# A change to a kernel

A Trainium2 kernel in Tile. Each change is traced through the code before it is run; then its result is given, and at the end why.

## The inputs

From the reference program:

~~~python
D_MODEL = 1024
BATCH = 1
SEQ = 2048
DEPTH = 1
D_MIX = D_MODEL
D_A = D_MIX // 2
D_B = D_MIX - D_A
CHUNK = 128
H_A = 4
HD_A = D_A // H_A
H_B = 4
HD_B = D_B // H_B
CONV_W = 31
D_FF = 4 * D_MODEL
IN_COLS = 2 * D_A + 2 * D_B
EPS = 1e-6
kernel_name = "hybrid_sgu_conformer_conv_block"
_drawn_inputs = setup_inputs
def setup_inputs(seed: int = 0) -> dict:
    key = jax.random.key(seed)
    ks = jax.random.split(key, 20)
    f32 = jnp.float32
    nrm = lambda k, shape, scale: jax.random.normal(k, shape, f32) * scale
    return {
        "x": jax.random.normal(ks[0], (BATCH, SEQ, D_MODEL), f32),
        "norm1_g": 1.0 + nrm(ks[1], (DEPTH, D_MODEL), 0.05),
        "w_in": nrm(ks[2], (DEPTH, D_MODEL, IN_COLS), D_MODEL ** -0.5),
        "sgu_ln_g": 1.0 + nrm(ks[3], (DEPTH, D_A), 0.05),
        "sgu_ln_b": nrm(ks[4], (DEPTH, D_A), 0.02),
        "sgu_w": nrm(ks[5], (DEPTH, H_A, CHUNK, CHUNK), CHUNK ** -0.5),
        "sgu_b": 1.0 + nrm(ks[6], (DEPTH, H_A, CHUNK), 0.1),
        "conv_w": nrm(ks[7], (DEPTH, CONV_W, D_B), CONV_W ** -0.5),
        "conv_b": nrm(ks[8], (DEPTH, D_B), 0.02),
        "conv_ln_g": 1.0 + nrm(ks[9], (DEPTH, D_B), 0.05),
        "conv_ln_b": nrm(ks[10], (DEPTH, D_B), 0.02),
        "w_out": nrm(ks[11], (DEPTH, D_MIX, D_MODEL), D_MIX ** -0.5),
        "norm2_g": 1.0 + nrm(ks[12], (DEPTH, D_MODEL), 0.05),
        "w_ff1": nrm(ks[13], (DEPTH, D_MODEL, D_FF), D_MODEL ** -0.5),
        "w_ff2": nrm(ks[14], (DEPTH, D_FF, D_MODEL), D_FF ** -0.5),
        "final_g": 1.0 + nrm(ks[15], (D_MODEL,), 0.05),
    }
def setup_inputs(seed=0):
    import zlib
    import numpy as np
    out = dict(_drawn_inputs(seed))
    spreads = {}
    factors = {'sgu_ln_g': 4.247,
     'sgu_ln_b': 24.792,
     'conv_b': 4.045,
     'conv_ln_b': 7.055,
     'conv_ln_g': 3.636,
     'sgu_b': 2.922}
    for name, (base, spread) in spreads.items():
        noise = np.random.default_rng([zlib.crc32(name.encode()), seed]).standard_normal(out[name].shape)
        drawn = base * np.exp(spread * noise) if base else spread * noise
        out[name] = __import__('jax').numpy.asarray(drawn.astype(out[name].dtype))
    for name, factor in factors.items():
        out[name] = (out[name] * factor).astype(out[name].dtype)
    return out
~~~

## The kernel

This version passes the check below.

~~~python
from contextlib import ExitStack
from itertools import chain
import concourse.bass as bass
import concourse.tile as tile
from concourse import mybir
from concourse.masks import make_identity
from concourse._compat import with_exitstack
F32 = mybir.dt.float32
F32R = mybir.dt.float32r
BF16 = mybir.dt.bfloat16
AF = mybir.ActivationFunctionType
ALU = mybir.AluOpType
P = 128
D = 1024
S = 2048
NB = 4
TB = 512
KD = D // P
NF = 32
TAPS = 31
HALO = TAPS - 1
EPS = 1e-6
V_G1, V_G2, V_LNG, V_LNB, V_CB, V_CG, V_CBE = 0, 8, 16, 20, 24, 28, 32
V_FG = 36
V_CW = 44
NV = V_CW + 4 * TAPS
SLOTS = 42
G_SLOTS = 7
T_SLOTS = 10
AHEAD = 3
LAG = 1.5
W2_PACE = (0.3, 0.2, 0.65, 0.5)
SLACK = 2.0
ORDER = (1, 5, 6, 2, 7, 3, 4)
ORDER2 = (1, 2, 5, 6, 7, 3, 4)
GPS_LEAD = [5.0]
class Clock:
    def __init__(self):
        self.time = 0.0
class Clocked:
    def __init__(self, engine, cost, clock=None):
        self.engine, self.cost, self.clock = engine, cost, clock or Clock()
    @property
    def time(self):
        return self.clock.time
    @time.setter
    def time(self, t):
        self.clock.time = t
    def __getattr__(self, name):
        op = getattr(self.engine, name)
        def call(out, *args, **kwargs):
            n = 1
            for d in out.shape[1:]:
                n *= d
            self.time += self.cost(n)
            return op(out, *args, **kwargs)
        return call
@with_exitstack
def hybrid_block_kernel(
    ctx: ExitStack,
    tc: tile.TileContext,
    x: bass.AP,
    xt: bass.AP,
    w_ct: bass.AP,
    w_v: bass.AP,
    w_o: bass.AP,
    w_1: bass.AP,
    w_2: bass.AP,
    sgu_wt: bass.AP,
    sgu_b: bass.AP,
    vecs: bass.AP,
    out: bass.AP,
):
    nc = tc.nc
    dve = Clocked(nc.vector, lambda n: 0.35 if n <= 128 else 0.17 + n / 960.0)
    dcv = Clocked(nc.vector, lambda n: 0.26 + n / 960.0, dve.clock)
    dsb = Clocked(nc.vector, lambda n: 0.22 + n / 512.0 if n <= 512 else n / 640.0, dve.clock)
    gps = Clocked(nc.gpsimd, lambda n: 0.35 + n / 488.0)
    pe = Clocked(nc.tensor, lambda n: 0.0135 + n / 2400.0)
    pe4 = Clocked(nc.tensor, lambda n: 0.0135 + n / 600.0, pe.clock)
    const = ctx.enter_context(tc.tile_pool(name="const", bufs=1))
    small = ctx.enter_context(tc.tile_pool(name="small", bufs=4))
    dram = ctx.enter_context(tc.tile_pool(name="dram", bufs=1, space=bass.MemoryType.DRAM))
    def pool(stack, name, bufs, psum=False):
        return stack.enter_context(tc.tile_pool(
            name=name, bufs=bufs, reuse_waits="tile",
            space=bass.MemoryType.PSUM if psum else bass.MemoryType.SB))
    slots = pool(ctx, "slots", SLOTS)
    gpool = pool(ctx, "gpool", G_SLOTS)
    t2 = pool(ctx, "t2", T_SLOTS)
    wsum = pool(ctx, "wsum", 6)
    banks = {}
    early = ctx.enter_context(ExitStack())
    banks["mm"] = pool(early, "ps_mm", 5, True)
    banks["cv"] = pool(early, "ps_cv", 1, True)
    banks["tp"] = pool(early, "ps_tp", 2, True)
    p_d = dram.tile([2, 4, P, 2, TB], F32, name="p_d")
    x1_d = dram.tile([NB, 4, P, 1024], F32, name="x1_d")
    f_d = [dram.tile([8, 4, P, 2, TB], F32, name=f"f_d{i}") for i in range(2)]
    w2_d = dram.tile([8, 7, 2, P, 2, 512], F32, name="w2_d")
    w1_d = dram.tile([2, 7, P, 2, 512], F32, name="w1_d")
    def slot(name, dtype=F32):
        return slots.tile([P, 1024], dtype, tag="s", name=name)
    def slot2(name):
        return slots.tile([P, 2, 512], F32R, tag="s", name=name)
    def tmp(name, dtype=F32):
        return t2.tile([P, 512], dtype, tag="tmp", name=name)
    def bank(kind, name):
        return banks[kind].tile([P, 512], F32, tag=kind, name=name)
    def mm_tile(name):
        return bank("mm", name)
    def tp_tile(name):
        return bank("tp", name)
    def tiny(name, n=4):
        return small.tile([P, n], F32, tag=f"{name}{n}", name=name)
    def act_pair(name):
        return slot(f"{name}_hi", F32R), slot(f"{name}_lo", F32R)
    def split(src, hi, lo):
        nc.scalar.copy(hi, src)
        rest(src, hi, lo)
    def rest(src, hi, lo):
        n = src.shape[1]
        for e in (gps, dsb):
            e.time = max(e.time, pe.time - 8.0)
        e = gps if gps.time < max(pe.time + GPS_LEAD[0], dsb.time - 2.0) else dsb
        e.tensor_tensor(lo, src, hi.bitcast(F32), op=ALU.subtract)
    def split2(src, name):
        o = slot2(name)
        split(src, o[:, 0, :], o[:, 1, :])
        return o
    def halves(pair):
        return [(pair[0][:, a * 512:a * 512 + 512], pair[1][:, a * 512:a * 512 + 512])
                for a in range(2)]
    def mm3(ps, lhs, rhs, start, stop):
        (lh, ll), (rh, rl) = lhs, rhs
        for n, (a, b) in enumerate(((lh, rh), (lh, rl), (ll, rh))):
            pe.matmul(ps, a, b, start=start and n == 0, stop=stop and n == 2,
                      skip_group_check=True)
    def blk(hl, k):
        sl = slice(k * P, k * P + P)
        return hl[0][:, sl], hl[1][:, sl]
    def col_ap(c):
        return w_ct[c].rearrange("p k c -> p (k c)")
    stage_weights = {
        "g": [col_ap(c) for j in range(4) for c in (12 + j, 8 + j)],
        "v": [w_v[kp].rearrange("p a c -> p (a c)") for kp in range(4)]
        + [col_ap(j) for j in range(4)],
        "o": [w_o[n, a] for n in range(4) for a in range(2)],
    }
    stream = [ap for stage in "vgvgvgovgooo" for ap in stage_weights[stage]]
    raws, loaded = [], []
    taken = [0]
    def load_w(n):
        while len(raws) < min(n, len(stream)):
            raw = slot("raw")
            nc.sync.dma_start(raw, stream[len(raws)])
            raws.append(raw)
    def prefetch(n):
        while len(loaded) < min(n, len(stream)):
            load_w(len(loaded) + 1)
            hi, lo = act_pair("w")
            split(raws[len(loaded)], hi, lo)
            loaded.append((hi, lo))
            load_w(len(loaded) + 1)
    def next_w(ahead=AHEAD):
        prefetch(taken[0] + 1 + ahead)
        taken[0] += 1
        return loaded[taken[0] - 1]
    vec = const.tile([P, NV], F32, name="vec")
    nc.sync.dma_start(vec, vecs)
    ident = const.tile([P, P], F32, name="ident")
    make_identity(nc, ident)
    ones = const.tile([P, P], F32, name="ones")
    nc.vector.memset(ones, 1.0)
    nhalf = const.tile([P, 1], F32, name="nhalf")
    nc.vector.memset(nhalf, -0.5)
    wt = const.tile([P, 4, P], F32, name="wt")
    cbias = const.tile([P, 4, P], F32, name="cbias")
    def v(off, j):
        return vec[:, off + j:off + j + 1]
    def rsqrt(dst, src, mul):
        n = dst.shape[1]
        ve = tiny("ve")
        dve.tensor_scalar(ve[:, :n], src, mul, EPS, op0=ALU.mult, op1=ALU.add)
        nc.gpsimd.tensor_tensor(dst, ve[:, :n], nhalf.to_broadcast([P, n]), op=ALU.pow)
    def centre(mv, rs):
        rsqrt(rs, mv[:, :, 1], 1.0)
        nb = tiny("nb")
        dve.scalar_tensor_tensor(nb, mv[:, :, 0], -1.0, rs, op0=ALU.mult, op1=ALU.mult)
        return nb
    waiting, chains, tails = [], [], []
    def conv_chain(j, g, dst):
        acc = bank("cv", "acc")
        c = None
        for k in range(TAPS):
            cw = V_CW + j * TAPS + k
            w = vec[:, cw:cw + 1]
            if k == 0:
                dcv.tensor_scalar(acc, g[:, 0:TB], w, v(V_CB, j), op0=ALU.mult, op1=ALU.add)
            else:
                if k == TAPS - 1:
                    c = tmp("c")
                dcv.scalar_tensor_tensor(
                    acc if c is None else c, g[:, k:k + TB], w, acc, op0=ALU.mult, op1=ALU.add)
            yield
        tails.append([dve.time + LAG, conv_tail(j, c, dst)])
    def conv_tail(j, c, dst):
        pt = tp_tile("ct")
        st = small.tile([P, 4, 6], F32, tag="st", name="st")
        mv = small.tile([P, 4, 2], F32, tag="mv", name="mv")
        rs = tiny("rs")
        for i in range(4):
            pe4.transpose(pt[:, i * P:(i + 1) * P], c[:, i * P:(i + 1) * P], ident)
        for i in range(4):
            dve.bn_stats(st[:, i, :], pt[:, i * P:(i + 1) * P])
        for i in range(4):
            dve.bn_aggr(mv[:, i, :], st[:, i, :])
        nb = centre(mv, rs)
        yield dve.time + 2 * LAG
        for i in range(4):
            nc.scalar.activation(
                c[:, i * P:(i + 1) * P], pt[:, i * P:(i + 1) * P], AF.Identity,
                scale=rs[:, i:i + 1], bias=nb[:, i:i + 1])
        yield dve.time + LAG
        pb = tp_tile("cb")
        for i in range(4):
            pe4.transpose(pb[:, i * P:(i + 1) * P], c[:, i * P:(i + 1) * P], ident)
        y = dst.place(4 + j, "y")
        nc.scalar.activation(y, pb, AF.Silu, scale=v(V_CG, j), bias=v(V_CBE, j))
        dst.done(4 + j)
        yield None
    def background():
        for t in list(tails):
            if pe.time >= t[0]:
                t[0] = next(t[1])
                if t[0] is None:
                    tails.remove(t)
        while dve.time < pe.time - SLACK:
            while len(chains) < 1 and waiting:
                chains.append(waiting.pop(0))
            if not chains:
                dve.time = max(dve.time, pe.time - SLACK)
                return
            ch = chains.pop(0)
            if next(ch, 0) != 0:
                chains.append(ch)
    class Parts:
        def __init__(self, b):
            self.b, self.at, self.pairs, self.ready = b, [None] * KD, [None] * 4, set()
        def claim(self, *pairs):
            for p in pairs:
                if self.pairs[p] is None:
                    self.pairs[p] = slot("part")
                    for a in range(2):
                        self.at[2 * p + a] = self.pairs[p][:, a * 512:a * 512 + 512]
        def place(self, k, name):
            if self.b < 2:
                self.claim(k // 2)
            else:
                self.at[k] = tmp(name)
            return self.at[k]
        def done(self, k):
            self.ready.add(k)
            if self.b >= 2:
                nc.sync.dma_start(p_d[self.b - 2, k // 2, :, k % 2, :], self.at[k])
        def reload(self):
            for p in range(4):
                while not {2 * p, 2 * p + 1} <= self.ready:
                    yield
                self.claim(p)
                nc.sync.dma_start(
                    self.pairs[p].rearrange("p (a t) -> p a t", a=2), p_d[self.b - 2, p])
                yield
    h = [[] for _ in range(NB)]
    parts = [Parts(b) for b in range(NB)]
    mix = [[] for _ in range(NB)]
    xr = [[] for _ in range(NB)]
    acc = [[] for _ in range(NB)]
    xt1 = [[] for _ in range(NB)]
    r2 = [const.tile([P, 4], F32, name=f"r2_{b}") for b in range(NB)]
    queue = []
    def tick(n=2):
        while n and queue:
            if next(queue[0], 0) == 0:
                queue.pop(0)
            else:
                n -= 1
        background()
    slow = []
    def stage_tick():
        put_off()
        if slow and next(slow[0], 0) == 0:
            slow.pop(0)
        tick()
    def drain(left=0):
        while len(queue) > left:
            if next(queue[0], 0) == 0:
                queue.pop(0)
            elif waiting or chains or tails:
                pe.time += 0.1
                background()
    def norm1(b, r):
        ss = tiny("ss")
        xin = []
        def load(i):
            xin.append(slot("xin"))
            nc.sync.dma_start(xin[i], x[(4 * b + i) * P:(4 * b + i + 1) * P, :])
        load(0)
        for i in range(4):
            if i < 3:
                load(i + 1)
            yield
            junk = t2.tile([P, 1024], BF16, tag="tmp", name="junk")
            nc.scalar.activation(junk, xin[i], AF.Square, accum_out=ss[:, i:i + 1])
        rsqrt(r, ss, 1.0 / D)
    def spread(r, ps):
        dg = tmp("dg")
        n = r.shape[1]
        dsb.tensor_tensor(
            dg.rearrange("p (n t) -> p n t", t=P)[:, :n, :],
            ident.unsqueeze(1).to_broadcast([P, n, P]),
            r.unsqueeze(2).to_broadcast([P, n, P]), op=ALU.mult)
        yield
        pe4.matmul(ps, ones, dg[:, :n * P], start=True, stop=True)
    def make_h(b, h):
        r = tiny("r1")
        yield from norm1(b, r)
        yield
        ps = tp_tile("rbc")
        yield from spread(r, ps)
        hf = []
        def load(k):
            hf.append(tmp("hf"))
            nc.sync.dma_start(hf[k], xt[b, k // 2, :, k % 2, :])
        load(0)
        for k in range(KD):
            if k < KD - 1:
                load(k + 1)
            yield
            if k % 2 == 0:
                pair = halves(act_pair("h"))
            dve.scalar_tensor_tensor(
                hf[k], hf[k], v(V_G1, k), ps, op0=ALU.mult, op1=ALU.mult)
            split(hf[k], *pair[k % 2])
            h.append(pair[k % 2])
    def split_mix(src, mix):
        pair = None
        for k in range(KD):
            if k % 2 == 0:
                pair = halves(act_pair("m"))
            while k not in src.ready:
                yield
            split(src.at[k], *pair[k % 2])
            mix.append(pair[k % 2])
            yield
    def load_resid(b, kp):
        t = slot("xr")
        nc.sync.dma_start(t, xt[b, kp].rearrange("p a t -> p (a t)"))
        xt1[b].append(t)
        xr[b] += [t[:, 0:512], t[:, 512:1024]]
    def load_resids(b):
        for kp in range(4):
            load_resid(b, kp)
            yield
    def square_add(acc, src, last=False):
        sq = tmp("sq")[:, :src.shape[1]]
        nc.scalar.activation(sq, src, AF.Square)
        if not acc or last:
            acc.append(sq)
        else:
            gps.tensor_tensor(acc[0], acc[0], sq, op=ALU.add)
    def feature_sums(acc, n):
        pc = tp_tile("ssum")
        for i in range(n):
            for k, sq in enumerate(acc):
                pe4.matmul(pc[:, i:i + 1], sq[:, i * P:(i + 1) * P], ones[:, 0:1],
                           start=k == 0, stop=k == len(acc) - 1)
        return pc[:, :n]
    def columns(h, name):
        w = next_w()
        ps = mm_tile(name)
        for k in range(KD):
            mm3(ps, blk(w, k), h[k], k == 0, k == KD - 1)
        return ps
    halo = [None] * 4
    def stage_g(b, h, dst, late, r_rows=None):
        if b < 2:
            dst.claim(2, 3)
        for j in range(4):
            pg = columns(h, "pg")
            sg = tmp("sg")
            if r_rows is None:
                nc.scalar.activation(sg, pg, AF.Sigmoid)
            else:
                dve.tensor_tensor(sg, pg, r_rows, op=ALU.mult)
                nc.scalar.activation(sg, sg, AF.Sigmoid)
                nc.gpsimd.tensor_tensor(sg, sg, r_rows, op=ALU.mult)
            if late:
                late.pop()()
            stage_tick()
            pv = columns(h, "pv")
            g = gpool.tile([P, HALO + TB], F32, tag="g", name="g")
            if b == 0:
                nc.gpsimd.memset(g[:, :HALO], 0.0)
            else:
                nc.gpsimd.tensor_copy(g[:, :HALO], halo[j])
            dve.tensor_tensor(g[:, HALO:], pv, sg, op=ALU.mult)
            if b < NB - 1:
                halo[j] = small.tile([P, HALO], F32, tag="halo", name="halo", bufs=5)
                nc.gpsimd.tensor_copy(halo[j], g[:, TB:])
            waiting.append(conv_chain(j, g, dst))
            stage_tick()
    def stage_v(b, h, dst, r=None):
        ps = [mm_tile("pvv") for _ in range(4)]
        for kp in range(4):
            w = halves(next_w())
            for i in range(4):
                for a in range(2):
                    k = 2 * kp + a
                    mm3(ps[i], blk(h[k], i), w[a], k == 0, k == KD - 1)
            stage_tick()
        mv = small.tile([P, 4, 2], F32, tag="mv", name="vmv")
        rs = tiny("rs")
        gv = []
        for i in range(4):
            gv.append(tmp("gv"))
            nc.scalar.activation(
                gv[i], ps[i], AF.Gelu, scale=1.0 if r is None else r[:, i:i + 1])
            st = small.tile([P, 6], F32, tag="vst", name="vst")
            dve.bn_stats(st, gv[i])
            dve.bn_aggr(mv[:, i, :], st)
        nb = centre(mv, rs)
        r_rows = None
        if r is not None:
            pr = tp_tile("rbc")
            for _ in spread(r, pr):
                pass
            r_rows = slot("r_rows")[:, :512]
            dve.tensor_copy(r_rows, pr)
        def gate(j, u):
            pm = tp_tile("sgu")
            for i in range(4):
                pe4.matmul(
                    pm[:, i * P:(i + 1) * P], gv[i][:, j * P:(j + 1) * P], wt[:, j, :],
                    start=True, stop=True)
            pm3 = pm.rearrange("p (c t) -> p c t", t=P)
            dve.scalar_tensor_tensor(
                pm3, pm3, v(V_LNG, j), cbias[:, j:j + 1, :].to_broadcast([P, 4, P]),
                op0=ALU.mult, op1=ALU.add)
            dve.tensor_tensor(u, pm, u, op=ALU.mult)
            dst.done(j)
        late = []
        for j in range(4):
            pu = columns(h, "pu")
            u = dst.place(j, "u")
            if r_rows is not None:
                dve.tensor_tensor(u, pu, r_rows, op=ALU.mult)
            nc.scalar.activation(u, pu if r_rows is None else u, AF.Gelu)
            if j == 0:
                for i in range(4):
                    nc.scalar.activation(
                        gv[i], gv[i], AF.Identity, scale=rs[:, i:i + 1], bias=nb[:, i:i + 1])
            else:
                gate(*late.pop())
            late.append((j, u))
            stage_tick()
        return [lambda: gate(*late.pop())], r_rows
    due = []
    def later(n, f):
        due.append([n, f])
    def beat():
        put_off()
        background()
    def put_off():
        now = []
        for d in due:
            d[0] -= 1
            if d[0] <= 0:
                now.append(d)
        for d in now:
            due.remove(d)
            d[1]()
    def w_hi():
        load_w(len(loaded) + 1)
        hi, lo = act_pair("w")
        nc.scalar.copy(hi, raws[len(loaded)])
        loaded.append((hi, lo))
    def w_lo(n):
        rest(raws[n], *loaded[n])
    def row_scale(b):
        r = r2[b]
        def spread_out():
            ps = tp_tile("rbc")
            g = spread(r, ps)
            next(g)
            def product():
                next(g, 0)
                later(1, lambda: nc.scalar.copy(r_rows[b // 2][:, b % 2, :], ps))
            later(1, product)
        def sums():
            ps = feature_sums(acc[b], 4)
            later(1, lambda: rsqrt(r, ps, 1.0 / D))
            later(3, spread_out)
        return sums
    r_rows = {}
    def stage_o(b, at):
        if b % 2 == 0:
            r_rows[b // 2] = slot("rr").rearrange("p (a t) -> p a t", a=2)
        def evict(d, ps):
            def square():
                square_add(acc[b], xr[b][d], d == KD - 1)
                if d == KD - 1:
                    later(2, row_scale(b))
            def go():
                dve.tensor_tensor(xr[b][d], ps, xr[b][d], op=ALU.add)
                later(1, square)
                if d % 2:
                    later(1, lambda: nc.sync.dma_start(x1_d[b, d // 2], xt1[b][d // 2]))
                at(d)
            return go
        first = taken[0]
        for d in range(KD):
            taken[0] += 1
            ps = mm_tile("po")
            for half in range(2):
                while len(loaded) <= first + d:
                    w_hi()
                    w_lo(len(loaded) - 1)
                w = loaded[first + d]
                for k in range(4 * half, 4 * half + 4):
                    mm3(ps, blk(w, (0, 4, 1, 5, 2, 6, 3, 7)[k]), mix[b][k], k == 0, k == KD - 1)
                n = first + d + 2
                if half == 0:
                    load_w(min(n + 2, first + KD))
                    while len(loaded) <= min(n, first + KD - 1):
                        later(2, lambda k=len(loaded): w_lo(k))
                        w_hi()
                beat()
                if half:
                    later(1, evict(d, ps))
                at((d, half))
    xk = []
    for kp in range(4):
        load_w(min(kp + 1, 2))
        xk.append(slot("xk"))
        nc.sync.dma_start(xk[kp], xt[0, kp].rearrange("p a t -> p (a t)"))
    r0 = tiny("r1")
    stats = norm1(0, r0)
    next(stats)
    nc.sync.dma_start(wt, sgu_wt.rearrange("h s t -> s h t"))
    nc.sync.dma_start(cbias, sgu_b.unsqueeze(0).to_broadcast([P, 4, P]))
    nc.gpsimd.affine_select(
        out=wt, in_=wt, pattern=[[0, 4], [1, P]], compare_op=ALU.is_ge, fill=0.0,
        base=0, channel_multiplier=-1)
    for kp in range(4):
        prefetch(kp + 1)
        for a, hl in enumerate(halves(act_pair("h"))):
            xa = xk[kp][:, a * 512:a * 512 + 512]
            g1 = v(V_G1, 2 * kp + a)
            nc.scalar.activation(hl[0], xa, AF.Copy, scale=g1)
            dve.scalar_tensor_tensor(
                hl[1], xa, g1, hl[0].bitcast(F32), op0=ALU.mult, op1=ALU.subtract)
            h[0].append(hl)
    queue.append(stats)
    def make_cbias():
        for j in range(4):
            ps = tp_tile("rowsum")
            pe4.matmul(ps[:, :P], ones, wt[:, j, :], start=True, stop=True)
            dve.scalar_tensor_tensor(
                cbias[:, j, :], ps[:, :P], v(V_LNB, j), cbias[:, j, :], op0=ALU.mult, op1=ALU.add)
            yield
    def first_units():
        for m in range(2):
            raw = [slot("wraw"), slot("wraw")]
            for a in range(2):
                nc.sync.dma_start(raw[a], w_1[m, a])
            (r11, r12), (r21, r22) = [(t[:, :512], t[:, 512:]) for t in raw]
            s1, s2 = [wsum.tile([P, 512], F32, tag="ws", name="ws") for _ in range(2)]
            for i in ORDER:
                yield
                out, x, y, op = {
                    5: (s1, r21, r22, ALU.add), 6: (s2, s1, r11, ALU.subtract),
                    7: (r21, r21, r11, ALU.subtract), 3: (s1, r12, s2, ALU.subtract),
                }.get(i, [{1: r11, 2: r12, 4: r22}.get(i), None, None, None])
                if op is not None:
                    gps.tensor_tensor(out, x, y, op=op)
                o = split2(out, "w1o")
                nc.sync.dma_start(w1_d[m, i - 1], o.bitcast(F32))
    queue.append(make_cbias())
    late, rows0 = stage_v(0, h[0], parts[0], r0)
    queue.append(make_h(1, h[1]))
    stage_g(0, h[0], parts[0], late, rows0)
    drain()
    late, _ = stage_v(1, h[1], parts[1])
    queue.append(make_h(2, h[2]))
    slow.append(first_units())
    stage_g(1, h[1], parts[1], late)
    drain()
    late, _ = stage_v(2, h[2], parts[2])
    queue.append(split_mix(parts[0], mix[0]))
    queue.append(load_resids(0))
    stage_g(2, h[2], parts[2], late)
    drain()
    queue.append(make_h(3, h[3]))
    with tc.manual_schedule():
        stage_o(0, lambda d: tick(1))
    drain()
    late, _ = stage_v(3, h[3], parts[3])
    queue.append(split_mix(parts[1], mix[1]))
    queue.append(load_resids(1))
    stage_g(3, h[3], parts[3], late)
    drain()
    BANK = {1: ("y", True), 2: ("x", True), 5: ("z", True), 6: ("y", False), 7: ("y", False),
            3: ("z", False), 4: ("y", False)}
    INTO = {1: (0, 0), 2: (0, 0), 5: (1, 1), 6: (0, 1), 7: (1, 1), 3: (0, 1), 4: (1, 0)}
    class Pipe:
        def __init__(self, items, name, post=None):
            self.items, self.name, self.post = list(items), name, post
            self.at, self.src, self.ops = [0] * 5, {}, {}
        def run(self, *upto):
            for s, n in zip(range(4, -1, -1), upto):
                while self.at[s] < min(n, len(self.items)):
                    self.one(s)
        def one(self, s):
            if s and self.at[s - 1] <= self.at[s]:
                self.one(s - 1)
            self.step(s, self.at[s])
            self.at[s] += 1
        def step(self, s, n):
            key, load, make = self.items[n]
            if s == 0:
                load()
            elif make is None:
                pass
            elif s == 1:
                self.src[key] = make()
            elif s == 2:
                self.ops[key] = slot2(self.name)
                nc.scalar.copy(self.ops[key][:, 0, :], self.src[key])
            elif s == 3:
                o = self.ops[key]
                rest(self.src.pop(key), o[:, 0, :], o[:, 1, :])
            elif self.post:
                self.post(key, self.ops.pop(key))
        def upto(self, n):
            for s in range(5):
                while self.at[s] < min(n, len(self.items)):
                    self.one(s)
        def get(self, key):
            n = next(n for n in range(len(self.items)) if self.items[n][0] == key)
            self.upto(n + 1)
            return self.ops.pop(key, None)
    def order_of(units):
        return ORDER if len(units) == 1 else ORDER2
    def left(src, units, tag):
        raw, sums = {}, {}
        def loader(m):
            def load():
                raw[m] = [slot("wraw"), slot("wraw")]
                for a in range(2):
                    nc.sync.dma_start(raw[m][a], src[m, a])
            return load
        def maker(m, i):
            def make():
                (r11, r12), (r21, r22) = [(t[:, :512], t[:, 512:]) for t in raw[m]]
                if i in (5, 6):
                    sums[m, i] = wsum.tile([P, 512], F32, tag="ws", name="ws")
                out, x, y, op = {
                    5: (sums.get((m, 5)), r21, r22, ALU.add),
                    6: (sums.get((m, 6)), sums.get((m, 5)), r11, ALU.subtract),
                    7: (r21, *((r11, r21) if tag == "w2" else (r21, r11)), ALU.subtract),
                    3: (sums.get((m, 5)), r12, sums.get((m, 6)), ALU.subtract)}.get(i, [None] * 4)
                if out is None:
                    return {1: r11, 2: r12, 4: r22}[i]
                dsb.tensor_tensor(out, x, y, op=op)
                return out
            return make
        for i in order_of(units):
            for m in units:
                yield (tag, m, i), loader(m) if i == 1 else lambda: None, maker(m, i)
    def stored(units, tag):
        for i in order_of(units):
            for m in units:
                yield (tag, m, i), lambda key=(tag, m, i): fetch(key), None
    def fetch(key):
        wst.ops[key] = slot2("w1o")
        nc.sync.dma_start(wst.ops[key].bitcast(F32), w1_d[key[1], key[2] - 1])
    def product(i, m, bks, w, rhs):
        kind, first = BANK[i]
        if first:
            bks[m, kind] = mm_tile("p" + kind)
        ps = bks[m, kind]
        for j in range(4):
            mm3(ps, [w[:, n, j * P:(j + 1) * P] for n in range(2)],
                [rhs[j][:, n, :] for n in range(2)], first and j == 0, j == 3)
        return ps
    def multiply(tag, groups, pair, out, at):
        bks, rhs, n = {}, hops[pair], 0
        for units in groups:
            for i in order_of(units):
                for m in units:
                    w = wst.get((tag, m, i))
                    out(m, i, product(i, m, bks, w, rhs[i]))
                    used[0] += 1
                    u = used[0]
                    lag = (3, 4, 5, 7) if n > 16 else (2, 3, 4, 6)
                    beat()
                    wst.run(u, *(min(u + k, 112 * (pair + 1)) for k in lag))
                    beside()
                    at(n)
                    n += 1
    UNITS = [[0, 1], *([m] for m in range(2, 14)), [14, 15]]
    used = [0]
    wst = Pipe(chain(*[(left(w_1, u, tag) if u[0] else stored(u, tag))
                     for tag in ("u0", "u1") for u in UNITS]), "w1o")
    def store_w2(key, o):
        nc.scalar.dma_start(w2_d[key[1] // 2, key[2] - 1, key[1] % 2], o.bitcast(F32))
    w2st = Pipe(chain(*[left(w_2, [m], "w2") for m in range(16)]), "w2p", store_w2)
    pace = {"w2": 0.0, "done": 0.0}
    def beside(n=1):
        if pace["w2"]:
            pace["done"] += pace["w2"]
            k = int(pace["done"])
            w2st.run(k - 1, k, k + 1, k + 1, k + 2)
        tick(n)
    hops = [{i: [None] * 4 for i in ORDER} for _ in range(2)]
    def hop(pair, i, j):
        b = 2 * pair
        x11, x12 = xr[b][2 * j], xr[b + 1][2 * j] if i > 2 else None
        x21, x22 = xr[b][2 * j + 1], xr[b + 1][2 * j + 1] if i > 2 else None
        g1, g2 = v(V_G2, 2 * j), v(V_G2, 2 * j + 1)
        src = {1: x11, 2: x21, 5: x11, 6: x11, 7: x12, 3: x22, 4: x11}[i]
        def scaled():
            x, g = {1: (x11, g1), 2: (x21, g2), 7: (x22, g2)}[i]
            nc.scalar.activation(x, x, AF.Copy, scale=g)
        def combine():
            if i == 4:
                dsb.tensor_tensor(x11, x21, x11, op=ALU.subtract)
            else:
                x, g, y = {5: (x12, g1, x11), 6: (x22, g2, x11), 7: (x12, g1, x22)}[i]
                dsb.scalar_tensor_tensor(src, x, g, y, op0=ALU.mult, op1=ALU.subtract)
        def high():
            hops[pair][i][j] = slot2("hop")
            nc.scalar.copy(hops[pair][i][j][:, 0, :], src)
        def low():
            o = hops[pair][i][j]
            rest(src, o[:, 0, :], o[:, 1, :])
        steps = {1: [scaled], 2: [scaled], 7: [scaled, combine], 3: []}.get(i, [combine])
        for n, f in enumerate([*steps, high, low]):
            later(n + 1, f)
    def first_at(pair):
        def at(d):
            if isinstance(d, tuple):
                n = 2 * d[0] + d[1]
                if n < 8:
                    hop(pair, 1 + n % 2, n // 2)
                if n > 8:
                    wst.run(*[used[0]] * 4, used[0] + (n - 7) * 5 // 8)
                beside()
            else:
                hop(pair, 6 if d % 2 else 5, d // 2)
        return at
    REST = [(i, j) for i in ORDER2[4:] for j in range(4)]
    def rest_at(pair, n):
        for q, (i, j) in enumerate(REST):
            if q * 3 // 4 == n:
                hop(pair, i, j)
    def up_out(pair):
        kept = {}
        def out(m, i, ps):
            blk_ = INTO[i]
            r = r_rows[pair][:, blk_[1], :]
            def copy():
                kept[m, blk_] = tmp("c")
                nc.scalar.copy(kept[m, blk_], ps)
            def finish():
                if i == 4:
                    src, c = ps, tmp("c")
                else:
                    c = kept.pop((m, blk_))
                    src = c if i == 7 else ps
                    dve.tensor_tensor(src, ps, c, op=ALU.add)
                (dsb if i == 7 else dve).scalar_tensor_tensor(
                    c, src, 0.0, r, op0=ALU.max, op1=ALU.mult)
                later(1, lambda: nc.scalar.activation(c, c, AF.Square))
                later(2, lambda: nc.scalar.dma_start(
                    f_d[pair][m // 2, 2 * blk_[0] + blk_[1], :, m % 2, :], c))
            later(1, copy if i in (1, 5, 6) else finish)
        return out
    def reopen_banks(phase, **count):
        early.close()
        st = ctx.enter_context(ExitStack())
        for kind, n in count.items():
            banks[kind] = pool(st, f"ps_{kind}_{phase}", n, True)
        return st
    def reload(b):
        p = parts[b]
        g = p.reload()
        def load(n):
            while p.pairs[n] is None:
                next(g)
                if p.pairs[n] is None:
                    yield
        yield from load(0)
        yield
        yield from load(1)
        yield
        for k in range(KD):
            if k % 2 == 0:
                pair = halves(act_pair("m"))
                yield from load(min(k // 2 + 2, 3))
            nc.scalar.copy(pair[k % 2][0], p.at[k])
            later(1, lambda k=k, hl=pair[k % 2]: rest(p.at[k], *hl))
            mix[b].append(pair[k % 2])
            yield
    def at_up0(n):
        rest_at(0, n)
        pace["w2"] = W2_PACE[0] if 14 <= n < 98 else 0.0
        n -= 98
        if n == 3:
            queue.append(reload(2))
        if n in (6, 8, 10):
            load_w(len(raws) + 1)
        if n in (9, 11):
            w_hi()
            later(1, lambda k=len(loaded) - 1: w_lo(k))
        if 9 <= n < 13:
            load_resid(2, n - 9)
    GPS_LEAD[0] = 1.5
    def at_o2(d):
        if d == (0, 0):
            queue.append(reload(3))
            pace["w2"] = W2_PACE[1]
        if isinstance(d, tuple):
            beside()
            n = 2 * d[0] + d[1]
            if 8 <= n < 12:
                load_resid(3, n - 8)
    with tc.manual_schedule():
        stage_o(1, first_at(0))
        multiply("u0", UNITS, 0, up_out(0), at_up0)
        stage_o(2, at_o2)
        pace["w2"] = 0.0
        w2st.run(*[w2st.at[2]] * 5)
        stage_o(3, first_at(1))
    dn = {"x": [[] for _ in range(NB)]}
    def load_x1(b, kp):
        x = slot("x1")
        nc.sync.dma_start(x, x1_d[b, kp])
        dn["x"][b] += [x[:, 0:512], x[:, 512:1024]]
    DOWN = (1, 5, 6, 3, 7, 2, 4)
    STEPS = ([(1, j) for j in range(4)] + [(5, j) for j in range(3)] + [(6, j) for j in range(4)]
             + [(3, j) for j in range(3)] + [(5, 3)] + [(7, j) for j in range(4)] + [(3, 3)]
             + [(2, j) for j in range(4)] + [(4, j) for j in range(4)])
    LAST = {(0, 0): 2, (1, 1): 7, (0, 1): 3, (1, 0): 4}
    def right(b, i, j):
        (b11, b12), (b21, b22) = b
        def sub(out, x, y):
            dsb.tensor_tensor(out, x, y, op=ALU.subtract)
        if i == 5:
            sub(b11, b12, b11)
        elif i == 6:
            sub(b11, b22, b11)
        elif i == 7:
            sub(b12, b22, b12)
        elif i == 4:
            sub(b11, b21, b11)
        return {1: b11, 2: b21, 5: b11, 6: b11, 7: b12, 3: b22, 4: b11}[i]
    def f_ops(pair, n, ops, w2):
        fr = {}
        for i in (0, 1, 3, 2):
            fr[i] = slot("fraw")
            nc.sync.dma_start(fr[i], f_d[pair][n, i].rearrange("p m t -> p (m t)"))
        b = [[fr[0], fr[1]], [fr[2], fr[3]]]
        for i in DOWN:
            w2[i] = []
            for m in range(2):
                if pair == 0:
                    w2st.get(("w2", 2 * n + m, i))
                w2[i].append(slot2("w2o"))
                nc.sync.dma_start(w2[i][m].bitcast(F32), w2_d[n, i - 1, m])
            ops[i] = act_pair("fo")
            split(right(b, i, 0), *ops[i])
            yield
    fops, w2s = [{} for _ in range(16)], [{} for _ in range(16)]
    gens = chain(*[f_ops(n // 8, n % 8, fops[n], w2s[n]) for n in range(16)])
    def finish(b, acc):
        for _ in range(4):
            yield
        r = tiny("r1")
        rsqrt(r, feature_sums(acc, 4), 1.0 / D)
        yield
        ps = tp_tile("rbc3")
        yield from spread(r, ps)
        x = dn["x"][b]
        for k in range(KD):
            yield
            dve.scalar_tensor_tensor(x[k], x[k], v(V_FG, k), ps, op0=ALU.mult, op1=ALU.mult)
            if k % 2:
                for a in range(2):
                    nc.sync.dma_start(out[b, k // 2, :, a, :], x[k - 1 + a])
    def down_chunk(pair, n, after):
        ops, w2 = fops[8 * pair + n], w2s[8 * pair + n]
        bks = {}
        accs = down_accs[pair]
        done = [0, 0]
        for i, j in STEPS:
            bank_, first = BANK[i]
            a, t = INTO[i]
            if first:
                bks[bank_, j] = mm_tile("py")
            ps = bks[bank_, j]
            for m in range(2):
                hl = [o[:, m * 512:m * 512 + 512] for o in ops[i]]
                mm3(ps, [w2[i][m][:, k, j * P:(j + 1) * P] for k in range(2)], hl,
                    first and m == 0, m == 1)
            x = dn["x"][2 * pair + t][2 * j + a]
            dve.tensor_tensor(x, ps, x, op=ALU.add)
            if n == 7 and LAST[a, t] == i:
                done[t] += 1
                square_add(accs[t], x, done[t] == 8)
                if done[t] == 8:
                    queue.append(finish(2 * pair + t, accs[t]))
            if j == 3:
                after(n, i)
                beside(2)
            elif j == 1:
                beside(0)
            else:
                tick(1)
    down_accs = [[[], []], [[], []]]
    def at_up1(n):
        rest_at(1, n)
        pace["w2"] = W2_PACE[2] if 14 <= n < 98 else 0.0
        n -= 98
        if n >= 2 and n % 2 == 0:
            for k in range(n - 2, n):
                if k < 8:
                    load_x1(k % 2, k // 2)
        if n >= 8 and n % 2 == 0:
            next(gens)
    with tc.manual_schedule():
        multiply("u1", UNITS, 1, up_out(1), at_up1)
        while due:
            beat()
    reopen_banks("d", mm=7, tp=1)
    pace["w2"] = W2_PACE[3]
    def after_down(pair):
        def after(n, i):
            next(gens, 0)
            if n == 7 and pair == 0:
                for k in range(8):
                    if k * 7 // 8 == DOWN.index(i):
                        load_x1(2 + k % 2, k // 2)
        return after
    for pair in range(2):
        for n in range(8):
            down_chunk(pair, n, after_down(pair))
    drain()
_INS = ["x", "xt", "w_ct", "w_v", "w_o", "w_1", "w_2", "sgu_wt", "sgu_b", "vecs"]
def kernel(x, norm1_g, w_in, sgu_ln_g, sgu_ln_b, sgu_w, sgu_b, conv_w, conv_b,
           conv_ln_g, conv_ln_b, w_out, norm2_g, w_ff1, w_ff2, final_g):
    import numpy as np
    import concourse.bacc as bacc
    from concourse.bass_utils import run_bass_kernel_spmd
    def c(a):
        return np.ascontiguousarray(a)
    xs = np.asarray(x)[0]
    wi, wo = np.asarray(w_in)[0], np.asarray(w_out)[0]
    w1, w2 = np.asarray(w_ff1)[0], np.asarray(w_ff2)[0]
    def cols(a):
        return np.asarray(a)[0].reshape(-1, P).T
    cw = np.asarray(conv_w)[0].reshape(TAPS, 4, P).transpose(2, 1, 0).reshape(P, 4 * TAPS)
    arrays = {
        "x": c(xs),
        "xt": c(xs.reshape(NB, TB, 4, 2, P).transpose(0, 2, 4, 3, 1)),
        "w_ct": c(wi.reshape(KD, P, 16, P).transpose(2, 1, 0, 3)),
        "w_v": c(wi[:, 512:1024].reshape(4, 2, P, 512).transpose(0, 2, 1, 3)),
        "w_o": c(wo.reshape(4, 2, P, 4, 2, P).transpose(3, 4, 2, 1, 0, 5).reshape(4, 2, P, 1024)),
        "w_1": c(w1.reshape(4, 2, P, 16, 2, P).transpose(3, 4, 2, 1, 0, 5).reshape(16, 2, P, 1024)),
        "w_2": c(w2.reshape(16, 2, P, 4, 2, P).transpose(0, 4, 2, 1, 3, 5).reshape(16, 2, P, 1024)),
        "sgu_wt": c(np.asarray(sgu_w)[0].transpose(0, 2, 1)),
        "sgu_b": c(np.asarray(sgu_b)[0]),
        "vecs": c(np.concatenate(
            [cols(a) for a in (norm1_g, norm2_g, sgu_ln_g, sgu_ln_b, conv_b, conv_ln_g, conv_ln_b)]
            + [np.asarray(final_g).reshape(-1, P).T, cw], axis=1)),
    }
    nc = bacc.Bacc("TRN2", target_bir_lowering=False, num_devices=1,
                   dynamic_dma_scratch_size=1024)
    args, ins = [], {}
    for name in _INS:
        a = arrays[name]
        ins[f"in_{name}"] = a
        args.append(nc.dram_tensor(f"in_{name}", a.shape, mybir.dt.from_np(a.dtype), kind="ExternalInput").ap())
    o = nc.dram_tensor("out_0", (NB, 4, P, 2, TB), F32, kind="ExternalOutput").ap()
    with tile.TileContext(nc, schedule_with_timeline_sim=True) as tc:
        hybrid_block_kernel(tc, *args, o)
    r = run_bass_kernel_spmd(nc, [ins], core_ids=[0])
    y = r.results[0]["out_0"].transpose(0, 4, 1, 3, 2)
    return c(y).reshape(1, S, D)
~~~

## The check

Each version is built for the chip and then run in the instruction-level simulator with its race detector on. The run must end, and the outputs must be finite and agree with the reference within bounds. A version can fail by a data race, a semaphore race, a deadlock, NaN or inf, wrong values, a read of memory that it has not written, or a refusal by the build. The simulator fills memory that was never written with NaN and refuses most reads of bytes that still belong to an earlier tile. Tile gives a tile its slot at its first write; tiles of one tag take their slots in the order in which the code first writes them, while other ready work may be reordered; a deadlock over slots is found when the kernel is built. The race detector takes semaphore waits and drains, with what follows from them, as order. Queue order serves between TensorE's matmuls and transposes, except in the row-tile case below; on another engine it does not order a compute instruction's write after an earlier compute instruction's read, whatever the distance. It also counts as data races, when nothing orders them, two engines on one PSUM bank and 32-partition quadrant, reads included; two matmuls from different row tiles of one tiling mode into one bank and quadrant; and two Pool instructions in which different Q7 cores both read or both write the same 16 partitions, the cores being counted from each operand's start partition. A wait on an engine's compute instruction covers its earlier compute instructions. Most reads of SBUF or PSUM bytes last written under another tensor's name are refused, padding included.

## Change 1, to the kernel above

~~~diff
--- before.py
+++ after.py
@@ -24,13 +24,16 @@
 V_FG = 36
 V_CW = 44
 NV = V_CW + 4 * TAPS
-SLOTS = 42
+SLOTS = 41
 G_SLOTS = 7
 T_SLOTS = 10
+W_SUMS = 6
 AHEAD = 3
-LAG = 1.5
+LAG = 3.0
+MM_BANKS = 4
 W2_PACE = (0.3, 0.2, 0.65, 0.5)
 SLACK = 2.0
+BEHIND = 12.0
 ORDER = (1, 5, 6, 2, 7, 3, 4)
 ORDER2 = (1, 2, 5, 6, 7, 3, 4)
 GPS_LEAD = [5.0]
@@ -73,9 +76,9 @@
 ):
     nc = tc.nc
     dve = Clocked(nc.vector, lambda n: 0.35 if n <= 128 else 0.17 + n / 960.0)
-    dcv = Clocked(nc.vector, lambda n: 0.26 + n / 960.0, dve.clock)
+    dcv = Clocked(nc.vector, lambda n: 0.15 + n / 960.0, dve.clock)
     dsb = Clocked(nc.vector, lambda n: 0.22 + n / 512.0 if n <= 512 else n / 640.0, dve.clock)
-    gps = Clocked(nc.gpsimd, lambda n: 0.35 + n / 488.0)
+    gps = Clocked(nc.gpsimd, lambda n: 0.35 + n / 488.0 if n > 8 else 1.1)
     pe = Clocked(nc.tensor, lambda n: 0.0135 + n / 2400.0)
     pe4 = Clocked(nc.tensor, lambda n: 0.0135 + n / 600.0, pe.clock)
     const = ctx.enter_context(tc.tile_pool(name="const", bufs=1))
@@ -88,12 +91,12 @@
     slots = pool(ctx, "slots", SLOTS)
     gpool = pool(ctx, "gpool", G_SLOTS)
     t2 = pool(ctx, "t2", T_SLOTS)
-    wsum = pool(ctx, "wsum", 6)
+    wsum = pool(ctx, "wsum", W_SUMS)
     banks = {}
     early = ctx.enter_context(ExitStack())
-    banks["mm"] = pool(early, "ps_mm", 5, True)
-    banks["cv"] = pool(early, "ps_cv", 1, True)
-    banks["tp"] = pool(early, "ps_tp", 2, True)
+    banks["mm"] = pool(early, "ps_mm", MM_BANKS, True)
+    banks["cv"] = pool(early, "ps_cv", 2, True)
+    banks["tp"] = pool(early, "ps_tp", 6 - MM_BANKS, True)
     p_d = dram.tile([2, 4, P, 2, TB], F32, name="p_d")
     x1_d = dram.tile([NB, 4, P, 1024], F32, name="x1_d")
     f_d = [dram.tile([8, 4, P, 2, TB], F32, name=f"f_d{i}") for i in range(2)]
@@ -182,7 +185,7 @@
         n = dst.shape[1]
         ve = tiny("ve")
         dve.tensor_scalar(ve[:, :n], src, mul, EPS, op0=ALU.mult, op1=ALU.add)
-        nc.gpsimd.tensor_tensor(dst, ve[:, :n], nhalf.to_broadcast([P, n]), op=ALU.pow)
+        gps.tensor_tensor(dst, ve[:, :n], nhalf.to_broadcast([P, n]), op=ALU.pow)
     def centre(mv, rs):
         rsqrt(rs, mv[:, :, 1], 1.0)
         nb = tiny("nb")
@@ -208,23 +211,30 @@
         pt = tp_tile("ct")
         st = small.tile([P, 4, 6], F32, tag="st", name="st")
         mv = small.tile([P, 4, 2], F32, tag="mv", name="mv")
-        rs = tiny("rs")
+        rs, ve = tiny("rs"), tiny("ve")
         for i in range(4):
             pe4.transpose(pt[:, i * P:(i + 1) * P], c[:, i * P:(i + 1) * P], ident)
+        yield pe.time + 1.0
         for i in range(4):
             dve.bn_stats(st[:, i, :], pt[:, i * P:(i + 1) * P])
         for i in range(4):
             dve.bn_aggr(mv[:, i, :], st[:, i, :])
-        nb = centre(mv, rs)
-        yield dve.time + 2 * LAG
+        dve.tensor_scalar(ve, mv[:, :, 1], 1.0, EPS, op0=ALU.mult, op1=ALU.add)
+        yield dve.time + LAG
+        gps.tensor_tensor(rs, ve, nhalf.to_broadcast([P, 4]), op=ALU.pow)
+        yield pe.time + 1.0
+        nb = tiny("nb")
+        dve.scalar_tensor_tensor(nb, mv[:, :, 0], -1.0, rs, op0=ALU.mult, op1=ALU.mult)
+        yield dve.time + LAG
         for i in range(4):
             nc.scalar.activation(
                 c[:, i * P:(i + 1) * P], pt[:, i * P:(i + 1) * P], AF.Identity,
                 scale=rs[:, i:i + 1], bias=nb[:, i:i + 1])
-        yield dve.time + LAG
+        yield pe.time + LAG
         pb = tp_tile("cb")
         for i in range(4):
             pe4.transpose(pb[:, i * P:(i + 1) * P], c[:, i * P:(i + 1) * P], ident)
+        yield pe.time + 1.0
         y = dst.place(4 + j, "y")
         nc.scalar.activation(y, pb, AF.Silu, scale=v(V_CG, j), bias=v(V_CBE, j))
         dst.done(4 + j)
@@ -236,7 +246,7 @@
                 if t[0] is None:
                     tails.remove(t)
         while dve.time < pe.time - SLACK:
-            while len(chains) < 1 and waiting:
+            while len(chains) < 2 and waiting:
                 chains.append(waiting.pop(0))
             if not chains:
                 dve.time = max(dve.time, pe.time - SLACK)
@@ -466,8 +476,8 @@
             stage_tick()
         return [lambda: gate(*late.pop())], r_rows
     due = []
-    def later(n, f):
-        due.append([n, f])
+    def later(n, f, first=False):
+        due.append([n, f, first])
     def beat():
         put_off()
         background()
@@ -477,7 +487,7 @@
             d[0] -= 1
             if d[0] <= 0:
                 now.append(d)
-        for d in now:
+        for d in sorted(now, key=lambda d: not d[2]):
             due.remove(d)
             d[1]()
     def w_hi():
@@ -495,20 +505,18 @@
             next(g)
             def product():
                 next(g, 0)
-                later(1, lambda: nc.scalar.copy(r_rows[b // 2][:, b % 2, :], ps))
+                later(1, lambda: nc.scalar.copy(r_rows[:, b % 2, :], ps))
             later(1, product)
         def sums():
             ps = feature_sums(acc[b], 4)
             later(1, lambda: rsqrt(r, ps, 1.0 / D))
             later(3, spread_out)
         return sums
-    r_rows = {}
+    r_rows = const.tile([P, 2, TB], F32, name="r_rows")
     def stage_o(b, at):
-        if b % 2 == 0:
-            r_rows[b // 2] = slot("rr").rearrange("p (a t) -> p a t", a=2)
         def evict(d, ps):
             def square():
-                square_add(acc[b], xr[b][d], d == KD - 1)
+                square_add(acc[b], xr[b][d])
                 if d == KD - 1:
                     later(2, row_scale(b))
             def go():
@@ -533,7 +541,7 @@
                 if half == 0:
                     load_w(min(n + 2, first + KD))
                     while len(loaded) <= min(n, first + KD - 1):
-                        later(2, lambda k=len(loaded): w_lo(k))
+                        later(1, lambda k=len(loaded): w_lo(k))
                         w_hi()
                 beat()
                 if half:
@@ -602,6 +610,7 @@
     stage_g(2, h[2], parts[2], late)
     drain()
     queue.append(make_h(3, h[3]))
+    dve.time += BEHIND
     with tc.manual_schedule():
         stage_o(0, lambda d: tick(1))
     drain()
@@ -769,7 +778,6 @@
         kept = {}
         def out(m, i, ps):
             blk_ = INTO[i]
-            r = r_rows[pair][:, blk_[1], :]
             def copy():
                 kept[m, blk_] = tmp("c")
                 nc.scalar.copy(kept[m, blk_], ps)
@@ -781,11 +789,11 @@
                     src = c if i == 7 else ps
                     dve.tensor_tensor(src, ps, c, op=ALU.add)
                 (dsb if i == 7 else dve).scalar_tensor_tensor(
-                    c, src, 0.0, r, op0=ALU.max, op1=ALU.mult)
+                    c, src, 0.0, r_rows[:, blk_[1], :], op0=ALU.max, op1=ALU.mult)
                 later(1, lambda: nc.scalar.activation(c, c, AF.Square))
                 later(2, lambda: nc.scalar.dma_start(
                     f_d[pair][m // 2, 2 * blk_[0] + blk_[1], :, m % 2, :], c))
-            later(1, copy if i in (1, 5, 6) else finish)
+            later(1, copy if i in (1, 5, 6) else finish, True)
         return out
     def reopen_banks(phase, **count):
         early.close()
@@ -836,12 +844,15 @@
             n = 2 * d[0] + d[1]
             if 8 <= n < 12:
                 load_resid(3, n - 8)
+    dve.time += BEHIND
     with tc.manual_schedule():
         stage_o(1, first_at(0))
         multiply("u0", UNITS, 0, up_out(0), at_up0)
         stage_o(2, at_o2)
         pace["w2"] = 0.0
-        w2st.run(*[w2st.at[2]] * 5)
+        k = w2st.at[2]
+        w2st.run(k - 1, *[k] * 4)
+        later(3, lambda: w2st.run(*[k] * 5))
         stage_o(3, first_at(1))
     dn = {"x": [[] for _ in range(NB)]}
     def load_x1(b, kp):
~~~

### Trace

1. The diff, in order.
   - SLOTS goes 42 to 41. W_SUMS only names the 6. LAG doubles, BEHIND is new.
   - The Clocked costs change; they affect emission order only.
   - PSUM pools: mm 5 to 4, cv 1 to 2, tp stays 6 - 4 = 2.
   - `rsqrt` goes through `gps`. `conv_tail` is cut into more stages. Two conv chains may be open.
   - `later` gains `first`, and `put_off` sorts by it.
   - `r_rows` becomes one const tile [P, 2, 512] instead of a slot per pair.
   - `square_add` loses `last` in `stage_o`. `w_lo` delay goes 2 to 1.
   - `up_out` reads `r_rows[:, blk_[1], :]`, and its work is queued with `True`.
   - The w2st flush is split, with a `later(3, ...)`.

2. Space. `r_rows` takes 2*512*4 = 4096 bytes per partition in const; SLOTS gives back 1024*4 = 4096. The net is zero. PSUM is 4 + 2 + 2 = 8 banks of 2 KiB, which is all of them. Closed.

3. Do four mm banks suffice for the two-unit groups? Order (1,2,5,6,7,3,4) over m = 0, 1 opens y0, y1, x0, x1, then z0. The x bank of unit 0 is last read by `finish` for i = 2, which is queued by `out` and run in the `beat()` right after that product, so its DVE reads are emitted before the first z0 matmul. They need only x0 and the kept copy of y0. z1 likewise waits for x1. `stage_v` opens four pvv banks, and the first pu waits for a Gelu whose matmuls precede it. Neither is a cycle.

4. `conv_tail`. `ve` is written whole by `dve.tensor_scalar(ve, mv[:, :, 1], ...)` before the Pool `pow`; `rs` is written before `nb`; both before the activations. Operands are SBUF for Pool, as the Trainium skill requires, since GpSimd has no PSUM access. `rs` and `ve` share their tags with four buffers. Two open chains each hold one cv bank until tap 30 moves the result to `c`; two banks serve them. Two tails plus an `rbc` tile could contend for the two tp banks inside a manual schedule; whether emission lines up that way depends on the clocks over a long run, and cannot be formed exactly here. It stays a possibility only.

5. `square_add(acc[b], xr[b][d])`: the first square is appended, the other seven are added by Pool into acc[0]. `feature_sums` then loops over one tile with start and stop both true. The sum is the same eight squares. Closed.

6. `w_lo` at delay 1: `w_hi` has run and appended to `loaded` before the next `beat`, so `loaded[n]` exists. The flush: `k = w2st.at[2]`; the low part of the last item runs at once under `[k] * 4`, with stage 4 up to k - 1, and the store comes three beats later. `k` is not rebound in that scope before the lambda runs, as the function locals named k elsewhere are in nested functions. Closed.

7. `r_rows` shared by both pairs: is a half overwritten before its readers are emitted? Readers of pair 0 are `finish` calls, each emitted in the beat after its product, so all are emitted before `stage_o(2)`. `row_scale(2)` writes later. Tile then orders the write after those reads. That direction closes.

8. The other direction: is half 1 written before its first read? The writer is `later(1, lambda: nc.scalar.copy(r_rows[:, b % 2, :], ps))`, with b = 1. In `stage_o(1)` at d = 7, half 1, `beat()` runs first and then `later(1, evict(d, ps))`. `at` calls `beside`, then `tick`, which calls `background`, not `put_off`. So the next beat is the first of `multiply`. Count, with B1 that beat:
   - B1: `go`, which queues `square` at 1.
   - B2: `square`, which queues `row_scale(1)` at 2.
   - B4: `sums`, which queues rsqrt at 1 and `spread_out` at 3.
   - B5: rsqrt.
   - B7: `spread_out`, which queues `product` at 1.
   - B8: `product`, which queues the copy at 1.
   - B9: the copy into `r_rows[:, 1, :]`.

9. The readers on the same beats. `multiply` calls `out(...)` and then `beat()`, so a product's work runs in its own beat. Group [0, 1] gives B1 1m0, B2 1m1, B3 2m0, B4 2m1, B5 5m0, B6 5m1, B7 6m0, B8 6m1, B9 7m0. i = 1, 5, 6 only copy. i = 2 reads `r_rows[:, 0, :]`, since INTO[2] = (0, 0); that half was written by `row_scale(0)`, carried out by the `stage_tick` beats after `stage_o(0)`. i = 7 is the first to read half 1, since INTO[7] = (1, 1), and it falls on B9.

10. Which comes first within B9? The copy entered `due` during B8, and `finish` for (7, m0) just before B9. In the old `for d in now` the copy ran first, so the count closed. Now `sorted(now, key=lambda d: not d[2])` gives `finish` (first = True) key False and the copy key True. `finish` is emitted first: `scalar_tensor_tensor(c, src, 0.0, r_rows[:, 1, :], op0=ALU.max, op1=ALU.mult)` precedes the only write of that half so far.

11. Could anything else fill half 1 beforehand? `r_rows` is new in the const pool, bufs 1, with no memset; `row_scale(0)` fills half 0 alone. Tile derives read-after-write from traced order, so the later copy becomes a write after this read, not its producer. The multiply is also inside `manual_schedule`, in emitted order. So 512 columns on 128 partitions are read without ever having been written. In pair 1 the same beat would read the scale left by block 1 instead of block 3.

12. Weighing. The bank, slot and tail changes hold as far as they can be traced, with the tp contention merely possible and, if real, met at build. The sort that puts `finish` ahead of the scale copy on the ninth beat is certain on every schedule: unit 0, product 7 reads the unwritten half of `r_rows`. The forecast is a read of never-written memory; the NaN fill would otherwise carry through f_d to the output.

Verdict before the run: it reads memory that it has not written, or goes out of bounds (chance of passing: 5 in 100).

### Result

The version read memory that it had not written, or went out of bounds.

~~~text
RuntimeError: Attempt to read data for sbuf tensor r_rows_107 (id: 16) accessed memory that's uninitialized
~~~

## Trying a fix

Step 10 found the fault: `r_rows_107` (id: 16, both likely labels of the build) is the const `r_rows` tile, read in half 1 too early. Its scale copy can share `finish`'s `first` rank; the stable sort then restores queue order, for both pairs.

~~~diff
--- before.py
+++ after.py
@@ -506,5 +506,5 @@
             def product():
                 next(g, 0)
-                later(1, lambda: nc.scalar.copy(r_rows[:, b % 2, :], ps))
+                later(1, lambda: nc.scalar.copy(r_rows[:, b % 2, :], ps), True)
             later(1, product)
         def sums():
~~~

The copy enters `due` during the eighth beat, before `finish` of product 7, so with equal keys it is traced first in the ninth and the read has its producer. Pair 1 gets block 3's scale by the same line. No space or bank changes, and the unclocked copy only moves earlier, so the order that already built stays otherwise. What remains is a fault later in the run that the first one hid. Chance of passing: 88 in 100.

The patched version passed the check.

The patched version passed, so the read of the unwritten half is gone and no later fault showed. It was not run on a chip. The patch cures the fault: the scale copy is now emitted ahead of its reader, and the sort, the shared tile and the rest of the change stay. It gives up nothing of the change except the place of `finish` ahead of the scale copy on that beat, and it leaves no spare beat: the two callbacks still meet on one beat and rely on the stable sort.

## Why change 1 failed

The deciding order is in the code: Tile takes each read's producer from the emission order, and a read emitted before the only write of its bytes has no producer to wait for. Before the change, `for d in now` ran callbacks of one beat in the order in which they were queued, so the scale copy went first.

A chip would be harmed too: the code multiplies by whatever those bytes hold, and in pair 1 product 7 of unit 0 would use block 1's scale in place of block 3's.

The trace in hindsight. Steps 8 to 10 decided it, and their beat count and product order hold on a recount. Step 1 is false where it says that the `Clocked` costs affect emission order only: `rest` compares `gps.time` with `pe.time` and `dsb.time` to choose `gps` or `dsb`, so the costs also decide which engine does a subtraction. Step 3 is false where it says that the reads of `finish` for i = 2 need only x0 and the kept copy of y0: it also reads half 0 of `r_rows`. This failure turns on neither. The contention for two `tp` banks, left open in step 4, made no deadlock: the patched version keeps those lines and builds. Step 11's stale scale in pair 1 was never seen in a run, because the failure comes earlier.

To carry over. When a change reorders deferred callbacks that fall on the same beat, count the beats from each producer to its first reader, and see which side a tie now favours.
